# A change to a kernel

A Trainium2 kernel in Tile. Each change is traced through the code before it is run; then its result is given, and at the end why.

## The inputs

From the reference program:

~~~python
D_MODEL = 1024
BATCH = 1
SEQ = 256
DEPTH = 2
GRID_W = 64
CTX_LEN = 256
HEAD_DIM = 64
BLK = 128
WINDOW = 128
ROPE_THETA = 10000.0
EPS = 1e-6
NEG = -1e30
N_HEADS_A = 8
N_KV_A = 2
GROUP_A = N_HEADS_A // N_KV_A
N_HEADS_B = 8
N_KV_B = 2
GROUP_B = N_HEADS_B // N_KV_B
QA_W = N_HEADS_A * HEAD_DIM
KVA_W = N_KV_A * HEAD_DIM
QB_W = N_HEADS_B * HEAD_DIM
KVB_W = N_KV_B * HEAD_DIM
IN_AB = QA_W + 2 * KVA_W + QB_W + 2 * KVB_W
AB_SPLITS = (QA_W, QA_W + KVA_W, QA_W + 2 * KVA_W, QA_W + 2 * KVA_W + QB_W, QA_W + 2 * KVA_W + QB_W + KVB_W)
MIX_AB = QA_W + QB_W
N_HEADS_C = 8
DV_C = 2 * HEAD_DIM
IN_C = 3 * N_HEADS_C * DV_C
MIX_C = N_HEADS_C * DV_C
N_GROUPS = 4
EXPERTS_PER_GROUP = 8
N_EXPERTS = N_GROUPS * EXPERTS_PER_GROUP
TOP_K = 2
D_EXPERT = 512
N_EVEN = (DEPTH + 1) // 2
N_ODD = DEPTH // 2
NSA_HEADS = 8
NSA_KV_GROUPS = 2
NSA_HEAD_DIM = 64
NSA_BRANCHES = 3
CMP_BLOCK = 32
CMP_STRIDE = 16
CMP_HIDDEN = 256
SEL_BLOCK = 64
N_SELECT = 16
N_LOCAL = 2
MLA_HEADS = 8
def setup_inputs(seed=0):
    out = dict(first_inputs(seed))
    for name, value in second_inputs(seed + 1).items():
        if name != "x":
            out[name + "_2"] = value
    return out
def setup_inputs(seed=0):
    import zlib
    import numpy as np
    out = dict(_drawn_inputs(seed))
    spreads = {}
    factors = {'norm_mix': 3.235,
     'qn_a': 8.0,
     'kn_a': 8.0,
     'sink_a': 8.0,
     'qn_b': 8.0,
     'kn_b': 8.0,
     'qn_c': 6.568,
     'kn_c': 6.87,
     'lam_c': 2.722,
     'b_group': 5.61,
     'b_expert': 8.0,
     'cmp_pos_k_2': 7.8,
     'mla_q_norm_2': 8.0,
     'mla_kv_norm_2': 3.194,
     'nsa_out_norm_2': 4.353,
     'mla_out_norm_2': 4.192,
     'mlp_norm_2': 2.843}
    for name, (base, spread) in spreads.items():
        noise = np.random.default_rng([zlib.crc32(name.encode()), seed]).standard_normal(out[name].shape)
        drawn = base * np.exp(spread * noise) if base else spread * noise
        out[name] = __import__('jax').numpy.asarray(drawn.astype(out[name].dtype))
    for name, factor in factors.items():
        out[name] = (out[name] * factor).astype(out[name].dtype)
    return out
~~~

## The kernel

This version passes the check below. Parts that the changes do not touch are left out, as marked.

~~~python
import math
from contextlib import ExitStack
import numpy as np
import concourse.bass as bass
import concourse.tile as tile
from concourse import mybir
F32 = mybir.dt.float32
F32R = mybir.dt.float32r
BF = mybir.dt.bfloat16
I32 = mybir.dt.int32
AF = mybir.ActivationFunctionType
ALU = mybir.AluOpType
# ... lines 13 to 15 left out
P = 128
D = 1024
KT = D // P
EPS = 1e-6
NEG = -1e30
def shape_constants():
    f = np.float32
    p = np.arange(P)
    cols, off = [], {}
# ... lines 25 to 45 left out
    off["kept"] = (0, sum(c.shape[1] for c in cols))
# ... lines 47 to 59 left out
    return np.ascontiguousarray(np.concatenate(cols, 1)), off
CONST, COFF = shape_constants()
HOW = ["av ap", "f", "av ap", "f"]
PHOW = "av ap"
OHOW = "av"
FILL0 = ["av ap"]*8
FILL1 = ["av ap"]*5
FILL2 = ["av ap"]*3
def merge(*streams):
    live = [[0, n, g] for g, n in streams if n]
    while live:
        s = min(live, key=lambda x: (x[0] + 0.5) / x[1])
        s[0] += 1
        try:
# ... lines 74 to 80 stand in the diff
        self.tc, self.nc, self.I, self.out, self.ctx = tc, tc.nc, I, out, ctx
        self.n = 0
        self.pro = []
        self.slots()
    def pool(self, name, bufs=1, space=None, ctx=None):
        kw = {} if space is DRAM else {"reuse_waits": "tile"}
        if space is not None:
            kw["space"] = space
        return (ctx or self.ctx).enter_context(self.tc.tile_pool(name=name, bufs=bufs, **kw))
    def t(self, pool, shape, dt=F32, tag=None, bufs=None):
        self.n += 1
        kw = {} if bufs is None else {"bufs": bufs}
        return pool.tile(list(shape), dt, tag=tag or f"u{self.n}", name=f"{tag or 'u'}_{self.n}", **kw)
    def setup(self, tmp):
        nc, I = self.nc, self.I
# ... lines 96 to 98 left out
        more = self.t(tmp, [P, CONST.shape[1] - o3])
# ... lines 100 to 104 left out
        nc.scalar.dma_start(out=more, in_=I["const"][:, o3:])
# ... lines 106 to 108 left out
        self.x = [self.t(self.cp, [P, D]) for _ in range(4)]
# ... lines 110 to 112 left out
        self.ident = self.c("ident")
# ... lines 114 to 121 left out
        more = {nm: more[:, COFF[nm][0] - o3:COFF[nm][0] - o3 + P] for nm in ("causal", "anti", "tri")}
# ... lines 123 to 143 left out
        nc, I = self.nc, self.I
# ... lines 145 to 153 left out
        self.ring = self.pool("ring")
# ... lines 155 to 159 left out
    def setup2(self):
        nc, I = self.nc, self.I
# ... lines 162 to 175 left out
        nc.tensor.transpose(tp[:, :64], rows[:64, 0, :], self.ident[:64, :64])
# ... lines 177 to 181 left out
    def psum(self, ctx, **bufs):
        self.n += 1
        self.ps, self.pb = self.pool(f"ps{self.n}", space=PSUM, ctx=ctx), bufs
# ... lines 185 to 189 left out
    def table(self, pool, *names):
        o = COFF[names[0]][0]
        t = self.t(pool, [P, COFF[names[-1]][0] + COFF[names[-1]][1] - o])
        self.nc.sync.dma_start(out=t, in_=self.I["const"][:, o:o + t.shape[1]])
        return [t[:, COFF[n][0] - o:COFF[n][0] - o + COFF[n][1]].rearrange("p (t d) -> p t d", t=2) for n in names]
    BASE = {"raw": 4, "wh": 4, "wl": 4}
    def slots(self, pool=None, raw=0, wh=0, wl=0):
        self.xpool, self.more, self.turn = pool, {"raw": raw, "wh": wh, "wl": wl}, {}
    def slot(self, kind, dt=F32R):
        if kind == "raw" and self.pro:
            return self.pro.pop(0)
        base, more = self.BASE[kind], self.more[kind]
        i = self.turn[kind] = (self.turn.get(kind, -1) + 1) % (base + more)
        if i < base:
            return self.t(self.ring, [P, 1024], dt, tag=kind, bufs=base)
        return self.t(self.xpool, [P, 1024], dt, tag="x" + kind, bufs=more)
    def weights(self, ap, how="av"):
        nc = self.nc
        nk, cols = ap.shape[0] // P, ap.shape[1]
        g = 1024 // cols
        out, how = [], (how or "").split()
        for n, k0 in enumerate(range(0, nk, g)):
            k = min(g, nk - k0)
            raw = self.slot("raw", F32)[:, :k * cols]
            nc.sync.dma_start(out=raw.rearrange("p (k f) -> p k f", k=k),
                              in_=ap[k0 * P:(k0 + k) * P, :].rearrange("(k p) f -> p k f", p=P))
            if not how:
                out += [(raw[:, i * cols:(i + 1) * cols], None) for i in range(k)]
                continue
            hi, lo = how[n % len(how)]
            wh, wl = (self.slot(w)[:, :k * cols] for w in ("wh", "wl"))
            if hi == "a":
                nc.scalar.activation(wh, raw, AF.Copy)
            else:
                nc.vector.tensor_copy(wh, raw)
            (nc.vector if lo == "v" else nc.gpsimd).tensor_tensor(out=wl, in0=raw, in1=wh.bitcast(F32), op=ALU.subtract)
            for i in range(k):
                c = slice(i * cols, (i + 1) * cols)
                out.append((wh[:, c], wl[:, c]))
        return out
    def w1(self, tag, bufs=2, dt=F32):
        return self.t(self.wk, [P, 256], dt, tag=tag, bufs=bufs)
    def w2(self, dt=F32, tag="w2", bufs=None):
        return self.t(self.wk, [P, 512], dt, tag=tag, bufs=bufs or self.n2)
    def split(self, hi, lo, src, psum=False):
        self.nc.scalar.activation(hi, src, AF.Copy)
        self.nc.vector.tensor_tensor(out=lo, in0=src, in1=hi.bitcast(F32), op=ALU.subtract)
    def mm3(self, o, xh, xl, wh, wl, start, stop):
        mm = self.nc.tensor.matmul
        mm(o, xh, wh, start=start, stop=False)
        mm(o, xh, wl, start=False, stop=False)
        mm(o, xl, wh, start=False, stop=stop)
# ... lines 242 to 252 left out
    def mod_chunk(self, l, n, how="av", tags=("f", "f")):
# ... lines 254 to 300 left out
    def row_rstd(self, xt, tag="junk"):
        nc = self.nc
        junk = self.w2(tag=tag, bufs=1).bitcast(BF)
        ssq = self.t(self.sm, [P, 1], tag="ssq", bufs=4)
        nc.scalar.activation(junk, xt, AF.Square, accum_out=ssq)
# ... lines 306 to 309 left out
        for xt in xs:
# ... lines 311 to 349 left out
    def norm_split(self, xs, A, B, pool, tag=None):
        h, lo = ([self.t(pool, [P, 2, 256], F32R, tag=tag, bufs=16 if tag else None) for _ in range(4)] for _ in range(2))
# ... lines 352 to 357 left out
    def mixer_ab(self):
        nc, I = self.nc, self.I
        es = ExitStack()
        self.sm = self.pool(f"sm{self.n}", ctx=es)
        self.psum(es, s=3, tp=2, o=1, pa=1, f=1)
# ... lines 363 to 369 left out
        oT = [[self.t(ap, [P, 4, 256], tag="oT", bufs=4) for _ in range(2)] for _ in range(2)]
# ... lines 371 to 384 left out
        self.wk, self.n2 = self.pool("abn", ctx=e2), 2
# ... lines 386 to 392 left out
        self.wk = self.pool("abq", ctx=e2)
        ak=ap; wo=self.wk
        QT, KTT, VT, scq = {}, {}, {}, {}
        w1 = lambda: self.t(self.wk, [P, 256], tag="w1", bufs=6)
        def sumsq(ps, nh, tag):
            sq = w1()[:, :nh * 64].rearrange("p (h d) -> p h d", h=nh)
# ... lines 399 to 402 left out
        def rope_gain(ps, nh, gi, tt):
# ... lines 404 to 407 left out
            t1 = w1()[:, :nh * 64].rearrange("p (h d) -> p h d", h=nh)
# ... lines 409 to 416 left out
        def qproc(ps, ab, g, tt):
# ... lines 418 to 421 left out
            hl = self.w2(F32R, "hl").rearrange("p (h d) -> p h d", h=4)
# ... lines 423 to 431 left out
        def kvproc(ps, ab, tt):
# ... lines 433 to 435 left out
            hl = self.w2(F32R, "hl").rearrange("p (h v d) -> p h v d", h=2, v=4)
# ... lines 437 to 454 left out
        def project(ab, tag):
            for j in range(3):
                c0 = 768 * ab + (512, 0, 256)[j]
                ws = self.weights(w_in[:, c0:c0 + 256], PHOW)
                for tt in range(4):
                    acc = self.P(tag)[:, 0:256]
                    h, lo = hT[tt // 2]
# ... lines 462 to 470 left out
        def attend(ab, units):
            ktT, vt = KTT[ab], VT[ab]
            for g, tt in units:
                k0, nk = (0, 4) if tt < 2 else (2, 2)
                qt, sc = QT[ab, g, tt], scq[ab, g, tt]
                who = tt // 2
                for hp in range(2):
# ... lines 478 to 501 left out
                    pr = [self.w2(tag="pr", bufs=4)[:, :nk * P] for _ in range(2)]
# ... lines 503 to 542 left out
        hl = {}
# ... lines 544 to 549 left out
        def output(who):
            gates = parts(who)
            oh, ol = hl[who]
            for n in range(2):
                ws = self.weights(w_out[:, n * 512:n * 512 + 512], OHOW)
                for i in range(2):
                    acc = self.P("s")
                    for k in range(KT):
                        self.mm3(acc, oh[k // 2][:, k % 2, i * P:(i + 1) * P], ol[k // 2][:, k % 2, i * P:(i + 1) * P],
                                 *ws[k], k == 0, k == KT - 1)
                    cs = slice(n * 512, n * 512 + 512)
                    t_ = self.w2(tag="hl")
                    nc.vector.tensor_tensor(out=t_, in0=acc, in1=gates[n], op=ALU.mult)
                    xt = self.x[2 * who + i]
                    nc.gpsimd.tensor_tensor(out=xt[:, cs], in0=xt[:, cs], in1=t_, op=ALU.add)
                    yield
# ... lines 566 to 569 left out
    def mixer_c(self):
        nc, I = self.nc, self.I
        lam_init = 0.8 - 0.6 * math.exp(-0.3)
        es = ExitStack()
        self.sm = self.pool(f"sm{self.n}", ctx=es)
        ap = self.pool("mc", ctx=es)
        self.psum(es, mm=2, tp=2, o=2)
        en = ExitStack()
        self.wk, self.n2 = self.pool("mcn", ctx=en), 2
        V = nc.vector
# ... lines 580 to 589 left out
        V.tensor_tensor(out=lp, in0=lamv[:, 0:4:2, :], in1=lamv[:, 1:4:2, :], op=ALU.mult)
        ls = self.t(ap, [P, 2])
        V.tensor_reduce(out=ls, in_=lp, axis=AX.X, op=ALU.add)
        nc.scalar.activation(ls, ls, AF.Exp)
        nlam = self.t(ap, [P, 1])
        V.tensor_tensor(out=nlam, in0=ls[:, 1:2], in1=ls[:, 0:1], op=ALU.subtract)
# ... lines 596 to 610 left out
        en = ExitStack()
        self.wk = wk = self.pool("mcw", ctx=en)
        oTh = self.t(ap, [P, KT, 256], F32R)
        oTl = self.t(ap, [P, KT, 256], F32R)
        def qk(ps, gi, tt, hl):
            sq = self.t(wk, [P, 4, 64], tag="w1", bufs=3)
# ... lines 617 to 623 left out
            else:
                t1 = self.t(wk, [P, 4, 64], tag="w1", bufs=3)
# ... lines 626 to 642 left out
        Q = {}
        def project(qi):
            kT = self.t(ap, [P, 4, 512], F32R, tag="kT", bufs=2)
            vt = self.t(ap, [P, 4, 2, 256], F32R, tag="vt", bufs=2)
            qT, sc = [], []
# ... lines 648 to 677 left out
        def attend(qi):
            qT, sc, kT, vt = Q.pop(qi)
            for tt in range(2):
                os = self.t(wk, [P, 2, P], tag="os", bufs=2)
                for j in range(2):
# ... lines 683 to 691 left out
                    pr = [self.w2(tag="pr", bufs=4) for _ in range(2)]
# ... lines 693 to 710 left out
                sq = self.t(wk, [P, 2, P], tag="w1", bufs=3)
# ... lines 712 to 728 left out
        self.wk = self.pool("mco", ctx=es)
        gate = self.gate_row(1, 2, 0, self.slot("raw", F32))
        self.out_proj(I["w_out_c"][0], oTh, oTl, gate)
        es.close()
    def out_proj(self, w, oh, ol, gate):
        nc = self.nc
        for n in range(2):
# ... lines 736 to 738 left out
            for i in range(2):
                for k in range(KT):
                    self.mm3(acc[:, i, :], oh[:, k, i * P:(i + 1) * P], ol[:, k, i * P:(i + 1) * P], *ws[k], k == 0, k == KT - 1)
                xt = self.x[i]
# ... lines 743 to 748 left out
    def moe(self, l, whos):
        nc, I, tc = self.nc, self.I, self.tc
        es = ExitStack()
        self.sm = self.pool(f"sm{self.n}", ctx=es)
        self.wk = wk = self.pool("moew", ctx=es)
        hTs = {who: self.t(wk, [P, 2, KT, P], tag="xp", bufs=2) for who in reversed(whos)}
        xs = [self.t(wk, [P, 512], tag=tag, bufs=2) for tag in ("hs", "ys") for _ in range(2)]
        mp = self.pool("moe", ctx=es)
        self.psum(es, mm=2, tp=3, o=1)
        NT = 2 * len(whos)
# ... lines 759 to 761 left out
        hh = [self.t(mp, [P, NT, D], F32R) for _ in range(2)]
        new_acc = lambda: [self.t(mp, [P, D], tag="acc", bufs=NT) for _ in range(NT)]
        pl = self.P("o")[:, :NT * 36].rearrange("p (t f) -> p t f", t=NT)
# ... lines 765 to 775 left out
        V, tt_, ts_, stt = nc.vector, nc.vector.tensor_tensor, nc.vector.tensor_scalar, nc.vector.scalar_tensor_tensor
        def red(x, op, shape=()):
# ... lines 778 to 819 left out
        oh = [first(de)]
        de2 = st(8, tag="d8", bufs=2)
        stt(de2, oh[0], NEG, de, op0=ALU.mult, op1=ALU.add)
# ... lines 823 to 834 left out
        pc = self.P("o")[:, :NT * 32].rearrange("p (t f) -> p t f", t=NT)
# ... lines 836 to 924 left out
        V.tensor_reduce(out=cmax, in_=cnt, axis=AX.X, op=ALU.max)
# ... lines 926 to 929 left out
        def up(e, xp, j):
            H = self.P("mm").rearrange("p (a b) -> p a b", a=2)
            hTp = self.P("o")
            for b, nm in enumerate(("w1", "w3")):
# ... lines 934 to 936 left out
                hs = self.t(wk, [P, 512], tag="hs", bufs=2)
# ... lines 938 to 960 left out
        def flush():
            for t in range(NT):
                xt = self.x[2 * whos[t // 2] + t % 2]
# ... lines 964 to 967 left out
        def scatter(yo, tk, w, mode):
# ... lines 969 to 971 left out
            for n in range(2):
# ... lines 973 to 976 left out
                for t in range(NT):
# ... lines 978 to 984 left out
                    else:
                        u = self.t(wk, [P, 512], tag="hs", bufs=2)
                        xt = self.x[2 * whos[t // 2] + t % 2]
# ... lines 988 to 991 left out
        more, self.more = self.more, dict.fromkeys(self.more, 0)
# ... lines 993 to 998 left out
        self.more = more
# ... lines 1000 to 1027 left out
    def overflow(self, l, NT, cnt, E, pos, vals, gather, lists, scatter, up, down):
        nc, tc = self.nc, self.tc
        V = nc.vector
        T = NT * P
        NB = 2 * T // 64
        es = ExitStack()
# ... lines 1034 to 1038 left out
        more = m0.rearrange("p a b -> p (a b)").rearrange("p (e n) -> p e n", e=32)
# ... lines 1040 to 1043 left out
        V.tensor_reduce(out=nb, in_=more, axis=AX.X, op=ALU.add)
# ... lines 1045 to 1061 left out
        V.tensor_reduce(out=el, in_=m1, axis=AX.X, op=ALU.add)
# ... lines 1063 to 1067 left out
        V.tensor_reduce(out=bl, in_=m1, axis=AX.X, op=ALU.add)
# ... lines 1069 to 1080 left out
        with tc.For_i(0, n, 1) as i:
# ... lines 1082 to 1086 left out
            for j in range(NT):
                g2 = [self.t(op, [P, 64], BF, tag="osel", bufs=2) for _ in range(2)]
# ... lines 1089 to 1097 left out
        es.close()
    def half_sum(self, dst, o, wk, n):
        nc = self.nc
        w = n * len(dst)
        tmp = self.t(wk, [64, 256], tag="otmp", bufs=2)[:, :w]
        nc.scalar.activation(tmp, o[64:P, :w], AF.Copy)
        for j, d in enumerate(dst):
            nc.vector.tensor_tensor(out=d, in0=o[0:64, j * n:(j + 1) * n], in1=tmp[:, j * n:(j + 1) * n], op=ALU.add)
# ... lines 1106 to 1108 left out
    def b2_attn(self, l):
        nc, I = self.nc, self.I
        V = nc.vector
        mm = nc.tensor.matmul
        es = ExitStack()
        self.sm = self.pool(f"sm{self.n}", ctx=es)
        ap = self.pool(f"b2{l}", ctx=es)
# ... lines 1116 to 1139 stand in the diff
                                in1=b[:, None, x * d // 2:(x + 1) * d // 2].to_broadcast([P, n, d // 2]), op=ALU.mult)
            nc.gpsimd.tensor_tensor(out=out, in0=out, in1=t1, op=ALU.add)
        w_in = I["w_in_2"][l]
        def project(c0, n, post):
            ws = self.weights(w_in[:, c0:c0 + n], B2H[0])
            for tt in range(2):
                acc = self.P("pa")[:, :n]
                for k in range(KT):
                    c = slice(tt * P, tt * P + P)
# ... lines 1149 to 1161 stand in the diff
                V.tensor_scalar(cn[:, a:b], acc[:, a:b], r, None, op0=ALU.mult)
            rope(kpe[:, tt:tt + 1, :], acc[:, None, 384:416], 1, r32a[:, tt], r32b[:, tt])
# ... lines 1164 to 1170 stand in the diff
            c = slice(tt * P, tt * P + P)
# ... lines 1172 to 1183 stand in the diff
                tp = self.P("tp")
                for j in range(4):
                    nc.tensor.transpose(tp[:96, j * P:(j + 1) * P], src[:, j, :].bitcast(F32), self.ident)
                nc.scalar.activation(dst[:96, i, :, tt * P:(tt + 1) * P],
                                     tp[:96].rearrange("p (h t) -> p h t", h=4), AF.Copy)
        def ups():
            wq = self.weights(I["w_q_up_2"][l], "av")
            wkv = self.weights(I["w_kv_up_2"][l], "av")[0]
            for hg in range(2):
                for tt in range(2):
                    c = slice(tt * P, tt * P + P)
                    acc = self.P("o")[:, :384]
                    n = slice(hg * 384, hg * 384 + 384)
# ... lines 1197 to 1203 stand in the diff
                    yield
                    acc = self.P("o")
# ... lines 1206 to 1212 stand in the diff
                    vv = mv[hg][:, tt]
# ... lines 1214 to 1229 stand in the diff
            nc.gpsimd.tensor_copy(hl[:, :, 2], hl[:, :, 1].bitcast(F32))
            tp = self.P("tp")
            for kv in range(2):
                for v in range(2):
                    nc.tensor.transpose(tp[:, (2 * v + kv) * P:(2 * v + kv + 1) * P],
                                        hl[:, kv, 2 * v:2 * v + 2, :].rearrange("p a b -> p (a b)").bitcast(F32), self.ident)
            nc.scalar.activation(kT[:, :, :, tt, b, :], tp.rearrange("p (v k t) -> p v k t", v=2, k=2), AF.Copy)
            o = vt[:, tt, b]
            nc.scalar.activation(o[:, :, 0:64], ps[:, 2:4], AF.Copy)
            V.tensor_tensor(out=o[:, :, 64:P], in0=ps[:, 2:4], in1=o[:, :, 0:64].bitcast(F32), op=ALU.subtract)
        def post_cs(acc, tt):
            ps = acc.rearrange("p (h d) -> p h d", d=64)
            rope(ctok[:, tt, 0], ps[:, 0:2], 2, r64a[:, tt], r64b[:, tt])
            nc.scalar.activation(ctok[:, tt, 1], ps[:, 2:4], AF.Copy)
            kv_branch(0, ps[:, 4:8], tt)
            tp = self.P("tp")
            for i in range(2):
                for kv in range(2):
                    nc.tensor.transpose(tp[:64, (2 * i + kv) * P:(2 * i + kv + 1) * P], ctok[:, tt, i, kv], self.ident)
            src = tp[:64].rearrange("p (i k t) -> p i k t", i=2, k=2)
            nc.scalar.activation(cT[0:64, :, :, tt * P:(tt + 1) * P], src, AF.Copy)
            if tt == 0:
                nc.scalar.activation(cT[64:P, :, :, 0:P - 1], src[:, :, :, 1:P], AF.Copy)
            else:
                nc.scalar.activation(cT[64:P, :, :, P - 1:2 * P - 1], src, AF.Copy)
        def post_wg(acc, tt):
# ... lines 1256 to 1264 stand in the diff
                tp = self.P("tp")
# ... lines 1266 to 1279 stand in the diff
                    for a in range(2):
                        V.tensor_tensor(out=xf[:, kv, 8 * a:8 * a + 8, :], in0=src[:, 0:16:2, a:a + 15],
                                        in1=pos[:, 8 * a:8 * a + 8, None].to_broadcast([P, 8, 15]), op=ALU.add)
                    oh = xt[:, :, kv * 32:kv * 32 + 15]
                    nc.scalar.activation(oh, xf[:, kv], AF.Copy)
                    V.tensor_tensor(out=xt[:, :, 64 + kv * 32:64 + kv * 32 + 15], in0=xf[:, kv], in1=oh.bitcast(F32),
# ... lines 1286 to 1288 left out
                w1 = I["cmp_w1_k_2" if i == 0 else "cmp_w1_v_2"][l]
                for q in range(4):
                    for k, (wh, wl) in enumerate(self.weights(w1[q * 512:q * 512 + 512, :], B2H[1])):
                        k += 4 * q
# ... lines 1293 to 1312 stand in the diff
                        V.tensor_tensor(out=hl[:, v], in0=kc, in1=hl[:, 0].bitcast(F32), op=ALU.subtract)
                    tp = self.P("tp")
                    for v in range(2):
                        nc.tensor.transpose(tp[:, v * 64:v * 64 + 64],
                                            hl[:, 2 * v:2 * v + 2, :].rearrange("p a b -> p (a b)").bitcast(F32), self.ident[:64, :64])
                    nc.scalar.activation(kcT.rearrange("p v k n -> p (v k n)"), tp[:, 0:128], AF.Copy)
                else:
# ... lines 1320 to 1322 left out
                               start=(f == 0), stop=(f == 1))
                    ocv = oc[:16, 0:128].rearrange("p (k d) -> p k d", k=2)
                    nc.scalar.activation(vc[:, :, 0:64], ocv, AF.Copy)
# ... lines 1326 to 1336 stand in the diff
                for tt in range(2):
                    nk = tt + 1
                    s2 = self.P("s").rearrange("p (a b) -> p a b", a=2)
                    c = slice(tt * P, tt * P + P)
                    for i, j in enumerate(js):
                        for n, (a, b) in enumerate(((0, 0), (0, 1), (1, 0))):
                            mm(s2[:, i, 0:nk * P], mq[hg][:96, a, j, c], mk[hg][:96, b, j, 0:nk * P], start=(n == 0), stop=False)
                        mm(s2[:, i, c], self.identb, self.causb, start=False, stop=True)
                    m = self.t(self.sm, [P, 2], tag="mm4", bufs=3)
# ... lines 1346 to 1352 stand in the diff
                    V.reciprocal(ssum, ssum)
                    nc.gpsimd.tensor_tensor(out=pr[:, :, 0:nk * P], in0=pr[:, :, 0:nk * P],
                                            in1=ssum[:, :, None].to_broadcast([P, 2, nk * P]), op=ALU.mult)
                    prs.append(pr)
                    yield
                for i, j in enumerate(js):
                    hh = 4 * hg + j
# ... lines 1360 to 1366 stand in the diff
                    for k in range(2):
                        c = slice(k * P, 256)
# ... lines 1369 to 1375 stand in the diff
            tc_ = slice(tt * P, tt * P + P)
            sc = self.P("o")[:, 0:128].rearrange("p (h n) -> p h n", h=8)
            for hh in range(8):
                for v in range(2):
                    mm(sc[:, hh, :], qT[:, hh, tc_], kcT[:, v, hh // 4, 0:16], start=(v == 0), stop=False)
                mm(sc[:, hh, :], self.identb, self.cmpmb[:, tt, hh, :], start=False, stop=True)
# ... lines 1382 to 1388 stand in the diff
            V.tensor_reduce(out=sm8, in_=pc, axis=AX.X, op=ALU.add)
            V.tensor_scalar(sm8, sm8, 1e-30, None, op0=ALU.max)
            V.reciprocal(sm8, sm8)
            V.tensor_tensor(out=sm8, in0=sm8, in1=gate[:, tt, :, 0], op=ALU.mult)
            V.tensor_tensor(out=pc, in0=pc, in1=sm8[:, :, None].to_broadcast([P, 8, 16]), op=ALU.mult)
            yield
            for hp in range(4):
# ... lines 1396 to 1402 stand in the diff
                    for v in range(2):
                        mm(s, q, kT[:, v, kv, 0:nk].rearrange("p t b k -> p (t b k)"), start=(v == 0), stop=False)
                    mm(s[:, tt * 256:tt * 256 + 256], self.identb, self.causb2.rearrange("p a k -> p (a k)"), start=False, stop=True)
                    sv = s.rearrange("p (t b k) -> p b t k", t=nk, b=2)
                    if nk == 1:
# ... lines 1408 to 1411 left out
                    for b in range(2):
                        nc.scalar.activation(pr[:, j, b], sv[:, b], AF.Exp, bias=m[:, j, b:b + 1], scale=0.125,
                                             accum_out=ssum[:, j, b:b + 1])
                V.reciprocal(ssum, ssum)
                V.tensor_tensor(out=ssum, in0=ssum, in1=gate[:, tt, 2 * hp:2 * hp + 2, 1:3], op=ALU.mult)
# ... lines 1417 to 1424 stand in the diff
                        for j in range(2):
                            nc.tensor.transpose(tp[:, (2 * b + j) * P:(2 * b + j + 1) * P], pr[:, j, b, t, :], self.ident)
                    self.split(ph[:, t], pl_[:, t], tp)
# ... lines 1428 to 1435 stand in the diff
                    mm(o, vc[:, kv, :], src, start=(i == 0), stop=False)
                for t in range(nk):
                    for b in range(2):
# ... lines 1439 to 1452 stand in the diff
                mm(so[:, 0:1], sq[:, i, :], self.ones, start=(i == 0), stop=(i == 3))
# ... lines 1454 to 1460 stand in the diff
        def output(br):
# ... lines 1462 to 1469 stand in the diff
                xt = self.x[tt]
                for n in range(2):
                    cs = slice(n * 512, n * 512 + 512)
                    acc = self.P("pa")
                    for i in range(4):
                        k = 4 * br + i
                        self.mm3(acc, oh[0][:, k, c], ol[0][:, k, c], *ws[n][i], i == 0, i == 3)
                    V.scalar_tensor_tensor(xt[:, cs], acc, rs[br, tt], xt[:, cs], op0=ALU.mult, op1=ALU.add)
                    yield
        def chain(*gs):
# ... lines 1480 to 1490 stand in the diff
        V = nc.vector
        es = ExitStack()
        self.sm = self.pool(f"sm{self.n}", ctx=es)
        ap = self.pool(f"ff{l}", ctx=es)
        self.psum(es, mm=2, tp=2, o=2)
        wk = self.pool(f"ffw{l}", ctx=es)
        self.wk, self.n2 = wk, 4
        self.slots(ap, 8, 3, 3)
        h = self.t(ap, [P, KT, 256], F32R)
        lo = self.t(ap, [P, KT, 256], F32R)
        def sink_f(kk, f=None):
            if f is None:
                return self.t(wk, [P, 2, 256], tag="w2", bufs=self.n2)
            self.split(h[:, 2 * kk:2 * kk + 2, :], lo[:, 2 * kk:2 * kk + 2, :], f)
        r0 = self.c1["mlp_norm_2"] + 8 * l
        self.norm_T(self.x[0:2], [self.colB[:, r0 + k:r0 + k + 1] for k in range(KT)], None, sink_f)
        acc = [self.P("mm").rearrange("p (a b) -> p a b", a=2) for _ in range(2)]
        def ff1(fb):
            ws = self.weights(I["w_ff1_2"][l][:, fb * 512:fb * 512 + 512])
            a = [self.t(wk, [P, 4, 256], F32R, tag="ah", bufs=4) for _ in range(2)]
            for f2 in range(2):
                p1 = self.P("o").rearrange("p (a b) -> p a b", a=2)
                for j in range(2):
                    f = 2 * f2 + j
                    for k in range(KT):
                        wh, wl = ws[k]
# ... lines 1517 to 1540 left out
        for tt in range(2):
            xt = self.x[tt]
# ... lines 1543 to 1547 left out
    def final(self):
        nc = self.nc
        es = ExitStack()
        self.sm = self.pool(f"sm{self.n}", ctx=es)
        wk = self.pool("fin", ctx=es)
        self.wk, self.n2 = wk, 2
# ... lines 1554 to 1591 left out
~~~

## The check

Each version is built for the chip and then run in the instruction-level simulator with its race detector on. The run must end, and the outputs must be finite and agree with the reference within bounds. A version can fail by a data race, a semaphore race, a deadlock, NaN or inf, wrong values, a read of memory that it has not written, or a refusal by the build. The simulator fills memory that was never written with NaN and refuses most reads of bytes that still belong to an earlier tile. Tile gives a tile its slot at its first write; tiles of one tag take their slots in the order in which the code first writes them, while other ready work may be reordered; a deadlock over slots is found when the kernel is built.

## Change 1, to the kernel above

~~~diff
--- before.py
+++ after.py
@@ -74,7 +74,9 @@
             next(s[2])
         except StopIteration:
             live.remove(s)
-B2H = ["av ap", "av ap", "av ap"]
+B2H = ["av", "av ap", "av ap"]
+B2S = [(0, 2, 2), (0, 2, 2), (0, 1, 1)]
+B2N = (3, 2)
 B2P = dict(s=3, tp=2, o=1, pa=2)
 class Kern:
     def __init__(self, tc, I, out, ctx):
@@ -1116,24 +1118,37 @@
         self.psum(es, **B2P)
         en = ExitStack()
         self.wk = self.pool(f"b2n{l}", ctx=en)
-        W = lambda n=4: self.t(wk, [P, 256 * n], tag=f"w{n}", bufs={1: 3, 2: 4, 4: 4}[n])
+        W = lambda kind, n, bufs=2: self.t(self.wk, [P, 256 * n], tag=kind, bufs=bufs)
         r64a, r64b, r32a, r32b = self.table(ap, "r64a", "r64b", "r32a", "r32b")
         w2c = self.t(ap, [P, 2, 2, 64])
         for i, nm in enumerate(("cmp_w2_k_2", "cmp_w2_v_2")):
             nc.sync.dma_start(out=w2c[:, i], in_=I[nm][l].rearrange("(k p) f -> p k f", p=P))
         c1 = lambda nm, n: [self.colB[:, self.c1[nm] + n * l + k:self.c1[nm] + n * l + k + 1] for k in range(n)]
-        h = self.t(ap, [P, KT, 256], F32R, tag="b8", bufs=8)
-        lo = self.t(ap, [P, KT, 256], F32R, tag="b8", bufs=8)
+        h, lo = (self.t(ap, [P, KT, 256], F32R, tag="b8", bufs=8) for _ in range(2))
         def sink_f(kk, f=None):
             if f is None:
                 return self.w2(tag="nf", bufs=2).rearrange("p (k t) -> p k t", k=2)
             self.split(h[:, 2 * kk:2 * kk + 2, :], lo[:, 2 * kk:2 * kk + 2, :], f)
         self.norm_T(self.x[0:2], c1("attn_norm_2", 8), None, sink_f)
         en.close()
-        self.wk = wk = self.pool(f"b2w{l}", ctx=es)
+        def phase(*more):
+            en.close()
+            self.wk = self.pool(f"b2w{self.n}", ctx=en)
+            self.slots(self.wk, *more)
+        b8 = lambda *shape: self.t(ap, [P] + list(shape), F32R, tag="b8", bufs=8)
+        mq, mk = [b8(2, 4, 256) for _ in range(2)], [b8(2, 4, 256) for _ in range(2)]
+        mv = [self.t(ap, [P, 2, 4, P], F32R, tag="mv", bufs=2) for _ in range(2)]
+        qT = b8(8, 256)
+        kT = b8(2, 2, 2, 2, P)
+        vt = self.t(ap, [P, 2, 2, 2, P], F32R)
+        gate = self.t(ap, [P, 2, 8, 3])
+        cT = self.t(ap, [P, 2, 2, 256])
+        kcT = self.t(ap, [P, 2, 2, 32], F32R)
+        vc = self.t(ap, [16, 2, P], F32R)
+        phase(*B2S[0])
         def rope(out, ps, n, a, b):
             d = a.shape[-1]
-            t1 = W(2)[:, :n * d].rearrange("p (n d) -> p n d", n=n)
+            t1 = W("t1", 2)[:, :n * d].rearrange("p (n d) -> p n d", n=n)
             V.tensor_tensor(out=t1, in0=ps, in1=a[:, None, :].to_broadcast([P, n, d]), op=ALU.mult)
             for x in range(2):
                 V.tensor_tensor(out=out[:, :, x * d // 2:(x + 1) * d // 2], in0=ps[:, :, (1 - x) * d // 2:(2 - x) * d // 2],
@@ -1149,13 +1164,14 @@
                     self.mm3(acc, h[:, k, c], lo[:, k, c], *ws[k], k == 0, k == KT - 1)
                 post(acc, tt)
                 yield
-        cqT = [self.t(ap, [P, 2, 256], F32R, tag="b2", bufs=4) for _ in range(2)]
-        ckT = [self.t(ap, [P, 256], F32R) for _ in range(2)]
-        kpe = self.t(ap, [P, 2, 32])
+        cqT = [self.t(self.wk, [P, 2, 256], F32R) for _ in range(2)]
+        ckT = [self.t(self.wk, [P, 256], F32R) for _ in range(2)]
+        kpe = self.t(self.wk, [P, 2, 32])
+        ctok = self.t(self.wk, [P, 2, 2, 2, 64])
         def post_lat(acc, tt):
-            cn = W(2)
+            cn = W("q", 2)
             for i, (a, b) in enumerate(((0, 256), (256, 384))):
-                junk = W(1)
+                junk = W("w1", 1)
                 ssq = self.t(self.sm, [P, 1], tag="ssq", bufs=4)
                 nc.scalar.activation(junk[:, :b - a], acc[:, a:b], AF.Square, accum_out=ssq)
                 r = self.rstd_from(ssq, 1, b - a, "rs")
@@ -1164,7 +1180,7 @@
             tp = self.P("tp")
             for j in range(3):
                 nc.tensor.transpose(tp[:, j * P:(j + 1) * P], cn[:, j * P:(j + 1) * P], self.ident)
-            f = W(2)
+            f = W("q", 2)
             gc = c1("mla_q_norm_2", 2) + c1("mla_kv_norm_2", 1)
             for j in range(3):
                 V.tensor_scalar(f[:, j * P:(j + 1) * P], tp[:, j * P:(j + 1) * P], gc[j], None, op0=ALU.mult)
@@ -1172,12 +1188,9 @@
             self.split(cqT[0][:, :, c], cqT[1][:, :, c], f[:, 0:256].rearrange("p (k t) -> p k t", k=2))
             self.split(ckT[0][:, c], ckT[1][:, c], f[:, 256:384])
         merge((project(1304, 416, post_lat), 2))
-        mq = [self.t(ap, [P, 2, 4, 256], F32R, tag="b8", bufs=8) for _ in range(2)]
-        mk = [self.t(ap, [P, 2, 4, 256], F32R, tag="b8", bufs=8) for _ in range(2)]
-        mv = [self.t(ap, [P, 2, 4, P], F32R, tag="mv", bufs=2) for _ in range(2)]
         def heads96(f, dst, tt):
-            hi = W(2)[:, 0:384].rearrange("p (h d) -> p h d", h=4).bitcast(F32R)
-            lo_ = W(2)[:, 0:384].rearrange("p (h d) -> p h d", h=4).bitcast(F32R)
+            hi = self.t(self.wk, [P, 384], tag="hi", bufs=2).rearrange("p (h d) -> p h d", h=4).bitcast(F32R)
+            lo_ = self.t(self.wk, [P, 384], tag="lo", bufs=2).rearrange("p (h d) -> p h d", h=4).bitcast(F32R)
             nc.scalar.activation(hi, f, AF.Copy)
             nc.gpsimd.tensor_tensor(out=lo_, in0=f, in1=hi.bitcast(F32), op=ALU.subtract)
             for i, src in enumerate((hi, lo_)):
@@ -1197,7 +1210,7 @@
                     for k in range(2):
                         self.mm3(acc, cqT[0][:, k, c], cqT[1][:, k, c], wq[k][0][:, n], wq[k][1][:, n], k == 0, k == 1)
                     av = acc.rearrange("p (h d) -> p h d", h=4)
-                    f = W(2)[:, 0:384].rearrange("p (h d) -> p h d", h=4)
+                    f = self.t(self.wk, [P, 4, 96], tag="f", bufs=2)
                     nc.scalar.activation(f[:, :, 0:64], av[:, :, 0:64], AF.Copy)
                     rope(f[:, :, 64:96], av[:, :, 64:96], 4, r32a[:, tt], r32b[:, tt])
                     heads96(f, mq[hg], tt)
@@ -1206,7 +1219,7 @@
                     n = slice(hg * 512, hg * 512 + 512)
                     self.mm3(acc, ckT[0][:, c], ckT[1][:, c], wkv[0][:, n], wkv[1][:, n], True, True)
                     av = acc.rearrange("p (h d) -> p h d", h=4)
-                    f = W(2)[:, 0:384].rearrange("p (h d) -> p h d", h=4)
+                    f = self.t(self.wk, [P, 4, 96], tag="f", bufs=2)
                     nc.scalar.activation(f[:, :, 0:64], av[:, :, 0:64], AF.Copy)
                     nc.gpsimd.tensor_copy(f[:, :, 64:96], kpe[:, tt, None, :].to_broadcast([P, 4, 32]))
                     heads96(f, mk[hg], tt)
@@ -1214,16 +1227,10 @@
                     nc.scalar.activation(vv[:, :, 0:64], av[:, :, 64:P], AF.Copy)
                     V.tensor_tensor(out=vv[:, :, 64:P], in0=av[:, :, 64:P], in1=vv[:, :, 0:64].bitcast(F32), op=ALU.subtract)
                     yield
-        qT = self.t(ap, [P, 8, 256], F32R, tag="b8", bufs=8)
-        kT = self.t(ap, [P, 2, 2, 2, 2, P], F32R, tag="b8", bufs=8)
-        vt = self.t(ap, [P, 2, 2, 2, P], F32R, tag="vt")
-        gate = self.t(ap, [P, 2, 8, 3])
-        cT = self.t(ap, [P, 2, 2, 256])
-        ctok = self.t(ap, [P, 2, 2, 2, 64], tag="b2", bufs=4)
         def kv_branch(b, ps, tt):
-            k = W(1)[:, 0:128].rearrange("p (h d) -> p h d", h=2)
+            k = W("w1", 1)[:, 0:128].rearrange("p (h d) -> p h d", h=2)
             rope(k, ps[:, 0:2], 2, r64a[:, tt], r64b[:, tt])
-            hl = W(2).rearrange("p (h v d) -> p h v d", h=2, v=4).bitcast(F32R)
+            hl = W("q", 2).rearrange("p (h v d) -> p h v d", h=2, v=4).bitcast(F32R)
             nc.scalar.activation(hl[:, :, 0], k, AF.Copy)
             nc.scalar.activation(hl[:, :, 3], k, AF.Copy)
             nc.gpsimd.tensor_tensor(out=hl[:, :, 1], in0=k, in1=hl[:, :, 0].bitcast(F32), op=ALU.subtract)
@@ -1256,9 +1263,9 @@
             kv_branch(1, acc[:, 0:256].rearrange("p (h d) -> p h d", d=64), tt)
             nc.scalar.activation(gate[:, tt].rearrange("p h b -> p (h b)"), acc[:, 256:280], AF.Sigmoid)
         def post_q(acc, tt):
-            q = W(2).rearrange("p (h d) -> p h d", h=8)
+            q = W("q", 2).rearrange("p (h d) -> p h d", h=8)
             rope(q, acc.rearrange("p (h d) -> p h d", h=8), 8, r64a[:, tt], r64b[:, tt])
-            hl = W(4).rearrange("p (h d) -> p h d", h=8).bitcast(F32R)
+            hl = W("hl", 4, 1).rearrange("p (h d) -> p h d", h=8).bitcast(F32R)
             nc.scalar.activation(hl[:, :, 0:64], q, AF.Copy)
             nc.gpsimd.tensor_tensor(out=hl[:, :, 64:P], in0=q, in1=hl[:, :, 0:64].bitcast(F32), op=ALU.subtract)
             for b in range(2):
@@ -1266,14 +1273,12 @@
                 for j in range(4):
                     nc.tensor.transpose(tp[:, j * P:(j + 1) * P], hl[:, 4 * b + j, :].bitcast(F32), self.ident)
                 nc.scalar.activation(qT[:, 4 * b:4 * b + 4, tt * P:(tt + 1) * P], tp.rearrange("p (h t) -> p h t", h=4), AF.Copy)
-        kcT = self.t(ap, [P, 2, 2, 32], F32R)
-        vc = self.t(ap, [16, 2, P], F32R)
         def compress():
             for i in range(2):
-                xt = self.t(ap, [P, 16, P], F32R, tag="b8", bufs=8)
+                xt = b8(16, P)
                 V.tensor_scalar(xt.rearrange("p a b -> p (a b)"), self.c("ident")[:, 0:1].to_broadcast([P, 2048]), 0.0, None,
                                 op0=ALU.mult)
-                xf = W(2)[:, 0:480].rearrange("p (k j n) -> p k j n", k=2, j=16)
+                xf = W("xf", 2, 1)[:, 0:480].rearrange("p (k j n) -> p k j n", k=2, j=16)
                 for kv in range(2):
                     src = cT[:, i, kv, :].rearrange("p (n s) -> p s n", s=16)
                     pos = self.posT[:, i, l, :]
@@ -1293,20 +1298,20 @@
                         mm(hc, xt[:, k, :], wh, start=(k == 0), stop=False)
                         mm(hc, xt[:, k, :], wl, start=False, stop=(k == 15))
                     yield
-                hs = W(1)
+                hs = W("w1", 1)
                 nc.scalar.activation(hs, hc, AF.Copy)
                 ht = self.P("pa")
                 for f in range(2):
                     mm(ht[:, f * 64:f * 64 + 64], hs[:, f * P:(f + 1) * P], self.c("ii"), start=True, stop=True)
-                g = W(1)[:, 0:128].rearrange("p (f r) -> p f r", f=2)
+                g = W("w1", 1)[:, 0:128].rearrange("p (f r) -> p f r", f=2)
                 nc.scalar.activation(g.rearrange("p f r -> p (f r)"), ht[:, 0:128], AF.Silu)
                 oc = self.P("pa")
                 if i == 0:
                     for f in range(2):
                         mm(oc[:64, 0:64], g[:, f, :], w2c[:, 0, f, :], start=(f == 0), stop=(f == 1))
-                    kc = W(1)[:64, 0:64]
+                    kc = W("w1", 1)[:64, 0:64]
                     nc.scalar.activation(kc, oc[:64, 0:64], AF.Copy)
-                    hl = W(1)[:64].rearrange("p (v d) -> p v d", v=4).bitcast(F32R)
+                    hl = W("w1", 1)[:64].rearrange("p (v d) -> p v d", v=4).bitcast(F32R)
                     for v in (0, 3):
                         nc.scalar.activation(hl[:, v], kc, AF.Copy)
                     for v in (1, 2):
@@ -1326,11 +1331,9 @@
                     V.tensor_tensor(out=vc[:, :, 64:P], in0=ocv, in1=vc[:, :, 0:64].bitcast(F32), op=ALU.subtract)
                 yield
         oT = [self.x[2].rearrange("p (k t) -> p k t", k=4), self.x[3].rearrange("p (k t) -> p k t", k=4)]
-        pts = [self.t(ap, [P, 2, 256], F32R, tag=f"mp{j}") for j in range(2)]
-        for j in range(2):
-            V.tensor_scalar(pts[j][:, 1, 0:P], self.ident, 0.0, None, op0=ALU.mult)
         sc96 = 96.0 ** -0.5
         def latent():
+            pts = [self.t(self.wk, [P, 2, 256], F32R, tag="pt", bufs=4) for _ in range(4)]
             for hp in range(4):
                 hg, js = hp // 2, (2 * (hp % 2), 2 * (hp % 2) + 1)
                 prs = []
@@ -1346,7 +1349,7 @@
                     V.tensor_reduce(out=m, in_=s2[:, :, 0:nk * P], axis=AX.X, op=ALU.max)
                     V.tensor_scalar(m, m, -sc96, None, op0=ALU.mult)
                     ssum = self.t(self.sm, [P, 2], tag="ms4", bufs=3)
-                    pr = W(2).rearrange("p (h k) -> p h k", h=2)
+                    pr = W("pr", 2, 4).rearrange("p (h k) -> p h k", h=2)
                     for i in range(2):
                         nc.scalar.activation(pr[:, i, 0:nk * P], s2[:, i, 0:nk * P], AF.Exp, bias=m[:, i:i + 1], scale=sc96,
                                              accum_out=ssum[:, i:i + 1])
@@ -1360,7 +1363,7 @@
                     tp = self.P("tp")
                     for b, (tt, k) in enumerate(((0, 0), (1, 0), (1, 1))):
                         nc.tensor.transpose(tp[:, b * P:(b + 1) * P], prs[tt][:, i, k * P:(k + 1) * P], self.ident)
-                    ph, pl_ = pts
+                    ph, pl_ = pts[2 * i:2 * i + 2]
                     self.split(ph[:, 0, :], pl_[:, 0, :], tp[:, 0:256])
                     self.split(ph[:, 1, P:256], pl_[:, 1, P:256], tp[:, 256:384])
                     o = self.P("o")
@@ -1369,7 +1372,7 @@
                         mm(o[:, c], mv[hg][:, k, j, :], ph[:, k, c], start=(k == 0), stop=False)
                         mm(o[:, c], mv[hg][:, k, j, :], pl_[:, k, c], start=False, stop=(k == 1))
                     r0 = 64 * (hh % 2)
-                    self.half_sum([oT[1][r0:r0 + 64, hh // 2, :]], o, wk, 256)
+                    self.half_sum([oT[1][r0:r0 + 64, hh // 2, :]], o, self.wk, 256)
                     yield
         def nsa(tt):
             nk = tt + 1
@@ -1382,7 +1385,7 @@
             mc = self.t(self.sm, [P, 8], tag="mc8", bufs=2)
             V.tensor_reduce(out=mc, in_=sc, axis=AX.X, op=ALU.max)
             V.tensor_scalar(mc, mc, -1e20, None, op0=ALU.max)
-            pc = self.t(wk, [P, 8, 16], tag="pc", bufs=2)
+            pc = self.t(self.wk, [P, 8, 16], tag="pc", bufs=2)
             V.tensor_tensor(out=pc, in0=sc, in1=mc[:, :, None].to_broadcast([P, 8, 16]), op=ALU.subtract)
             nc.scalar.activation(pc, pc, AF.Exp, scale=0.125)
             sm8 = self.t(self.sm, [P, 8], tag="sm8", bufs=2)
@@ -1396,7 +1399,7 @@
                 kv = hp // 2
                 m = self.t(self.sm, [P, 2, 2], tag="m22", bufs=3)
                 ssum = self.t(self.sm, [P, 2, 2], tag="s22", bufs=3)
-                pr = W(4)[:, 0:nk * 512].rearrange("p (h t b k) -> p h b t k", h=2, t=nk, b=2)
+                pr = W("pr", 4, B2N[0])[:, 0:nk * 512].rearrange("p (h t b k) -> p h b t k", h=2, t=nk, b=2)
                 for j in range(2):
                     s = self.P("s")[:, 0:nk * 256]
                     q = qT[:, 2 * hp + j, tc_]
@@ -1417,8 +1420,8 @@
                 for j in range(2):
                     for b in range(2):
                         (V if b else nc.gpsimd).tensor_scalar(pr[:, j, b], pr[:, j, b], ssum[:, j, b:b + 1], None, op0=ALU.mult)
-                ph = W(4).rearrange("p (t x) -> p t x", t=2).bitcast(F32R)
-                pl_ = W(4).rearrange("p (t x) -> p t x", t=2).bitcast(F32R)
+                ph = W("ph", 4, B2N[1]).rearrange("p (t x) -> p t x", t=2).bitcast(F32R)
+                pl_ = W("pl", 4, B2N[1]).rearrange("p (t x) -> p t x", t=2).bitcast(F32R)
                 for t in range(nk):
                     tp = self.P("tp")
                     for b in range(2):
@@ -1428,8 +1431,8 @@
                 tp = self.P("tp")
                 for j in range(2):
                     nc.tensor.transpose(tp[:16, j * P:(j + 1) * P], pc[:, 2 * hp + j, :], self.ident)
-                ch = self.t(wk, [16, 256], F32R, tag="ch", bufs=1)
-                cl = self.t(wk, [16, 256], F32R, tag="cl", bufs=1)
+                ch = self.t(self.wk, [16, 256], F32R, tag="ch", bufs=2)
+                cl = self.t(self.wk, [16, 256], F32R, tag="cl", bufs=2)
                 self.split(ch, cl, tp[:16, 0:256])
                 o = self.P("o")[:, 0:256]
                 for i, src in enumerate((ch, cl)):
@@ -1439,14 +1442,14 @@
                         st = vt[:, t, b, kv, :]
                         mm(o, st, ph[:, t, b * 256:b * 256 + 256], start=False, stop=False)
                         mm(o, st, pl_[:, t, b * 256:b * 256 + 256], start=False, stop=(t == nk - 1 and b == 1))
-                self.half_sum([oT[0][64 * j:64 * j + 64, hp, tc_] for j in range(2)], o, wk, P)
+                self.half_sum([oT[0][64 * j:64 * j + 64, hp, tc_] for j in range(2)], o, self.wk, P)
                 yield
         oh, ol = [], []
         gains = c1("nsa_out_norm_2", 4) + c1("mla_out_norm_2", 4)
         rs = {}
         def parts(br, tt):
             c = slice(tt * P, tt * P + P)
-            sq = W(2).rearrange("p (a b) -> p a b", a=4)
+            sq = W("sq", 2, 1).rearrange("p (a b) -> p a b", a=4)
             nc.scalar.activation(sq, oT[br][:, :, c], AF.Square)
             so = self.P("o")
             for i in range(4):
@@ -1454,7 +1457,7 @@
             ss = self.t(self.sm, [P, 1], tag="ssq", bufs=4)
             V.tensor_copy(ss, so[:, 0:1])
             rs[br, tt] = self.rstd_from(ss, 1, 512, "rs")
-            f = W(2).rearrange("p (a b) -> p a b", a=4)
+            f = W("f", 2, 1).rearrange("p (a b) -> p a b", a=4)
             for i in range(4):
                 (V if i % 2 else nc.gpsimd).tensor_scalar(f[:, i, :], oT[br][:, i, c], gains[4 * br + i], None, op0=ALU.mult)
             self.split(oh[0][:, 4 * br:4 * br + 4, c], ol[0][:, 4 * br:4 * br + 4, c], f)
@@ -1462,8 +1465,8 @@
             w = I["w_out_2"][l]
             ws = [self.weights(w[br * 512:br * 512 + 512, n * 512:n * 512 + 512], B2H[2]) for n in range(2)]
             if not oh:
-                oh.append(self.t(ap, [P, KT, 256], F32R, tag="b8", bufs=8))
-                ol.append(self.t(ap, [P, KT, 256], F32R, tag="b8", bufs=8))
+                oh.append(b8(KT, 256))
+                ol.append(b8(KT, 256))
             for tt in range(2):
                 parts(br, tt)
                 c = slice(tt * P, tt * P + P)
@@ -1480,11 +1483,15 @@
             for g in gs:
                 yield from g
         merge((chain(project(0, 512, post_q), project(1024, 280, post_wg), project(512, 512, post_cs)), 6),
-              (chain(ups()), 8))
+              (ups(), 8))
+        phase(*B2S[1])
         merge((latent(), 16), (compress(), 12))
-        merge((nsa(0), 5), (chain(output(1)), 4))
+        phase(*B2S[2])
+        merge((nsa(0), 5), (output(1), 4))
         merge((nsa(1), 5))
         merge((output(0), 4))
+        en.close()
+        self.slots()
         es.close()
     def b2_ff(self, l):
         nc, I = self.nc, self.I
~~~

### Trace

1. The hunks, in order.
- Constants: `B2H[0]` becomes "av"; new `B2S` (extra raw, wh, wl slots per phase) and `B2N`.
- `W` takes a tag and `bufs` and allocates from `self.wk`. `phase` closes `en`, opens a pool `b2w{n}` and calls `slots`. `mq, mk, mv, qT, kT, vt, gate, cT, kcT, vc` are declared earlier in `ap`.
- `rope`: tag "t1". `cqT, ckT, kpe, ctok` move to the phase-0 pool. `post_lat`, `kv_branch`, `post_q`: tags "q", "w1" (bufs 2), "hl" (bufs 1). `heads96`, `ups`: "hi", "lo", "f".
- `compress`: `xt` through `b8`, "xf" bufs 1, "w1" bufs 2 (was 3).
- `latent`: four `pts` under "pt", zero fill removed, "pr" bufs 4, `half_sum` on `self.wk`.
- `nsa`: "pc", "pr" 3, "ph", "pl" 2, "ch", "cl" 2. `parts`: "sq", "f" bufs 1. `output`: `b8`.
- End: two more `phase` calls, `en.close()`, `self.slots()`.

2. Is a tile of the phase-0 pool read after that pool closes? After `post_lat`, `cqT, ckT, kpe` are read only in `ups`; `ctok` is written and read in `post_cs`. Both run in the merge before `phase(*B2S[1])`. `compress` reads `cT`, `w2c`; `latent` reads `mq, mk, mv`; `nsa` reads `qT, kT, vt, gate, kcT, vc`. All are in `ap`, which lives until `es.close()`. `pts` is made inside the generator, whose body starts at the first `next`, so it lands in the phase-1 pool. `W` looks up `self.wk` at call time. Pools close in reverse order: `en` before `es`.

3. Does the removed zero fill leave unwritten bytes to be read? It covered `pts[j][:, 1, 0:P]`. The writes are `ph[:, 0, :]` and `ph[:, 1, P:256]`. The reads use `c = slice(k * P, 256)`: k=0 reads `[:, 0, 0:256]`, k=1 reads `[:, 1, 128:256]`. Each of the four tiles gets both splits before its matmuls, for i=0 `pts[0:2]`, for i=1 `pts[2:4]`. Columns 0:128 of row 1 are never an operand. Four tiles, four slots.

4. Does "w1" with 2 slots close a cycle in `compress`? In phase 1 only `compress` uses it. For i=0: `hs` takes slot A. `g` takes B, written from `ht`, whose matmuls are the last readers of `hs`. `kc` needs A, free once those matmuls end. `hl` needs B: the readers of `g` are the `oc` matmuls, which precede `kc`. `hl` reads `kc`, so two tiles are live. For i=1, `hs` needs `kc` released, which happens once `hl` is written. The use of `g` for i=1 is partly left out; the printed tail shows only `oc` matmuls. "xf" with one slot: the i=1 tile waits for the writes into `xt` of i=0, which come earlier in the same generator.

5. Phase-0 tags. "q" (2): `post_lat` holds `cn` then `f`; at tt=1 `cn` waits for the transposes of tt=0 and `f` for the splits of tt=0, both earlier. `post_q` holds one `q`, `kv_branch` one `hl`, each finished before a `yield`. "w1" (2): `junk` has no reader; `k` is single. "t1" is written and consumed within `rope`. "hl" (1): tt=1 waits for the eight transposes of tt=0, which need only "tp" banks drained by ScalarE copies that the scheduler places when ready. "f", "hi", "lo" are separate tags, one tile each per call.

6. Tag "b8", 8 slots: does the earlier declaration change anything? Slots come at first write. Phase 0 holds `h, lo, qT, mq[0], mk[0], mq[1], mk[1], kT`: eight. In phase 1 `xt` takes slots of `h`, `lo`, released after the last `project`. In phase 2 `oh`, `ol` take slots freed by `xt`, `mq` or `mk`. Every `b8` shape is 2048 elements.

7. Weight slots, phase 0: 6 wh and 6 wl, round robin over ring 0..3 then x0, x1. `project(1304, 416)`: g=2, four tiles, ring 0..3. The merge has weights 6 and 8; keys 0.5/6=0.083 and 0.5/8=0.0625, so `ups` starts. `wq` has two k tiles with 768 columns, g=1: x0, x1. `wkv` takes ring 0. All three stay live to the end of `ups`. `project(0, 512)` needs four tiles: turns 1, 2, 3 are ring, then turn 4 is an "xwh" tile, and both x slots belong to `wq`. Question: deadlock?

8. The fourth tile waits until a `wq` tile is released, after the last q matmuls of `ups` at hg=1, tt=1. Does `ups` need anything from the stalled `project`? It reads `cqT, ckT, kpe`, uses PSUM "o" (project uses "pa"), its own "f", "hi", "lo". It shares "t1" and "tp", whose first writes follow code order. The code order: ups step 1, project tt=0 with `post_q`, ups step 2, ups step 3, and so on. `post_q` at tt=0 calls `rope`, writing a "t1" tile from `acc`, which needs k=6, 7 from the fourth weight tile. Its transposes write "tp" tiles. Ups step 2 calls `heads96`, whose "tp" tiles come after those of `post_q` in code order; step 3 calls `rope` with a later "t1".

9. The last read of `wq` is in step 7: `acc = self.P("o")`, with o=1. That write needs the `acc` of step 6 released, and back along the chain the `acc` of step 3, which `rope` reads through `V.tensor_tensor(out=t1, in0=ps...)`. That "t1" must follow the "t1" of `post_q` tt=0, which needs the complete "pa" accumulation, which needs the "xwh" tile, which needs `wq` released at step 7. The cycle closes.

10. The counts in step 7 are checked. `phase` resets `turn`, so the first index is 0; 416 columns give g=2 and k0=0,2,4,6: indices 0..3. `wq` shape: the matmuls index `wq[k]`, k in 0..1, columns up to 768, so two slots, indices 4, 5. `wkv`: 128 rows, 1024 columns, index 0. In the old code `slots()` had no extras, so `wq` and `wkv` would take three of four ring slots, and `project` would take its tiles from ring too. The new call, `phase(*B2S[0])`, sets the printed values. A reuse of x0 alone (first-free) still needs the release of `wq[0]`, read at k=0 in step 7.

11. Remaining places. Phase 2 has 5 wh: `output(1)` takes two tiles per n, four in all: ring 0..3; `output(0)` takes x0, ring 0..2 after release. `nsa` holds one "pr", "ph", "pl" per hp. "pr" in phase 1 needs two live of four. The SBUF total cannot be formed, since other pools are left out; phase 0 adds 16 KiB of weight slots.

12. Weighing. The removed fill and the moved tiles close at steps 2 and 3. The cycle of steps 8 and 9 holds on every schedule: two x slots, both held by `wq`, against a fourth tile that `post_q` needs before `ups` can advance. A refusal for space is possible but not shown. The forecast is a deadlock over slots, found at build.

Verdict before the run: it deadlocks (chance of passing: 14 in 100).

### Result

The version deadlocked.

~~~text
DeadlockException: Deadlock detected!
Tile xwh_5966_22073 (needed by I-22075, InstActivation from kernel.py::224) is waiting for a slot of tag 'xwh' of pool 'b2w5895' (bufs=2); all of that tag's slots are held by xwh_5941_22007, xwh_5944_22013.
Tile o_6007_22287 (needed by I-22288, InstMatmult from kernel.py::241) is waiting for a slot of tag 'o' of pool 'ps5858' (bufs=1); all of that tag's slots are held by o_5986_22194.
Tile wh_6035_22420 (needed by I-22422, InstActivation from kernel.py::224) is waiting for a slot of tag 'wh' of pool 'ring' (bufs=4); all of that tag's slots are held by wh_5947_22019, wh_5997_22232, wh_6000_22238, wh_6032_22414.
Tile raw_6040_22430 (needed by I-22431, InstDMACopy from kernel.py::216) is waiting for a slot of tag 'raw' of pool 'ring' (bufs=4); all of that tag's slots are held by raw_5965_22071, raw_5993_22224, raw_6034_22418, raw_6037_22424.
If the tiles on a line above must be live at the same time, raise bufs= for their tag or give some of them another tag.
  line 1595, in kernel: with tile.TileContext(nc, schedule_with_timeline_sim=True) as tc:
~~~

## Trying a fix

Steps 8 and 9 found it: `xwh_5941`, `xwh_5944` are `wq`, and `xwh_5966` is the fourth tile of `project(0, 512)`. The later projects meet `wq` and `wkv` again (`wh_5947`). Loading `ups` weights per `hg` fits the two extras; projects then keep ring's four.

~~~diff
--- before.py
+++ after.py
@@ -1201,11 +1201,14 @@
                                      tp[:96].rearrange("p (h t) -> p h t", h=4), AF.Copy)
         def ups():
-            wq = self.weights(I["w_q_up_2"][l], "av")
-            wkv = self.weights(I["w_kv_up_2"][l], "av")[0]
             for hg in range(2):
+                self.slots(self.wk, *B2S[0])
+                self.turn = {"wh": 3, "wl": 3}
+                wq = self.weights(I["w_q_up_2"][l][:, hg * 384:hg * 384 + 384], "av")
+                wkv = self.weights(I["w_kv_up_2"][l][:, hg * 512:hg * 512 + 512], "av")[0]
+                self.slots()
                 for tt in range(2):
                     c = slice(tt * P, tt * P + P)
                     acc = self.P("o")[:, :384]
-                    n = slice(hg * 384, hg * 384 + 384)
+                    n = slice(0, 384)
                     for k in range(2):
                         self.mm3(acc, cqT[0][:, k, c], cqT[1][:, k, c], wq[k][0][:, n], wq[k][1][:, n], k == 0, k == 1)
@@ -1217,5 +1220,5 @@
                     yield
                     acc = self.P("o")
-                    n = slice(hg * 512, hg * 512 + 512)
+                    n = slice(0, 512)
                     self.mm3(acc, ckT[0][:, c], ckT[1][:, c], wkv[0][:, n], wkv[1][:, n], True, True)
                     av = acc.rearrange("p (h d) -> p h d", h=4)
~~~

Each `hg` needs one tile of 2 x 384 columns and one of 512, in `xwh` and `xwl`. The second pair follows the last reads of the first in code order. Projects need 4, 3 and 4 ring tiles, each group after the previous one's reads, so no slot waits on later code. No space is added. The risks are an SBUF total or a race hidden until now; the other tags recount cleanly, so a pass is likely. Chance of passing: 80 in 100.

The patched version passed the check.

The run confirms that the slot cycle is gone and that no further fault shows in the simulator; the patched version was not run on a chip. The patch cures the fault: `ups` holds two extras at a time, and its second pair of weights follows the last reads of the first. It gives up loading all `ups` weights at once, and the projects' use of the extras. The printed code shows no other place to mend.

## Why change 1 failed

The rule is the check's own: a tile gets its slot at its first write, tiles of one tag are first written in code order, and a tile keeps its slot until its last use. Waits for slots are safe when, at every one of them, each holder's last use comes earlier in the code; here the holders of `xwh` were read later, behind shared tags. Before the change `slots()` had no extras, so the fourth tile of `project(0, 512)` took a ring slot; `phase(*B2S[0])` made it an "xwh" tile, and `wq` holds both of those slots.

On a chip. The build stops while the instructions are being ordered, so no program exists and nothing reaches a chip.

The trace in hindsight. Step 8 lists the code order wrongly: by the merge keys `project` tt=1 (1.5/6) runs between `ups` step 2 and step 3 (2.5/8). The "t1" and "tp" tiles of `post_q` still come before those of step 3, so the cycle stands. Steps 7 and 9 decided it. The verdict rests on the printed `B2S[0]`. Step 4 rested partly on the left-out use of `g`. The patched version leaves those lines, the fill removed in step 3 and the "b8" count of step 6 as they were, and its pass bears these steps out. The space doubt of steps 11 and 12 is settled too: the patch keeps every pool's tags and slot counts, and the build fits.

To carry over. When a change resets or resizes a round-robin slot allocator under merged generators, number the turns by hand and mark the tiles that live through a whole stream. Then check that the other stream's tiles find slots without waiting on a release that itself needs those tiles, directly or through the write order of a shared tag.
